# A change to a kernel

A Trainium2 kernel in Tile. Each change is traced through the code before it is run; then its result is given, and at the end why.

## The inputs

From the reference program:

~~~python
D_MODEL = 1024
BATCH = 1
SEQ = 512
DEPTH = 2
N_MIXERS = 2
N_MLA = (DEPTH + 1) // 2
N_GLA = DEPTH // 2
MLA_HEADS = 8
QK_NOPE = 128
QK_ROPE = 64
V_HEAD = 128
Q_LORA = 384
KV_LORA = 256
ROPE_THETA = 10000.0
Q_BLOCK = 128
GLA_HEADS = 4
GLA_DK = D_MODEL // 2
GLA_DV = D_MODEL
GLA_HEAD_K = GLA_DK // GLA_HEADS
GLA_HEAD_V = GLA_DV // GLA_HEADS
GATE_RANK = 16
GATE_NORMALIZER = 16.0
CHUNK = 64
D_FF = 4 * D_MODEL
EPS = 1e-6
kernel_name = "hybrid_mla_gla_sqrelu_trunk"
_drawn_inputs = setup_inputs
def setup_inputs(seed: int = 0) -> dict:
    key = jax.random.key(seed)
    ks = jax.random.split(key, 20)
    def w(k, n, fan_in, fan_out):
        return jax.random.normal(k, (n, fan_in, fan_out), jnp.float32) * (fan_in ** -0.5)
    def gain(k, shape):
        return 1.0 + 0.01 * jax.random.normal(k, shape, jnp.float32)
    x = jax.random.normal(ks[0], (BATCH, SEQ, D_MODEL), jnp.float32)
    positions = jnp.broadcast_to(jnp.arange(SEQ, dtype=jnp.int32), (BATCH, SEQ))
    gla_in_width = 2 * GLA_DK + 2 * GLA_DV + GATE_RANK
    return {
        "x": x,
        "positions": positions,
        "norm_mix": gain(ks[1], (DEPTH, D_MODEL)),
        "norm_mlp": gain(ks[2], (DEPTH, D_MODEL)),
        "mla_w_in": w(ks[3], N_MLA, D_MODEL, Q_LORA + KV_LORA + QK_ROPE),
        "mla_q_norm": gain(ks[4], (N_MLA, Q_LORA)),
        "mla_w_uq": w(ks[5], N_MLA, Q_LORA, MLA_HEADS * (QK_NOPE + QK_ROPE)),
        "mla_kv_norm": gain(ks[6], (N_MLA, KV_LORA)),
        "mla_w_ukv": w(ks[7], N_MLA, KV_LORA, MLA_HEADS * (QK_NOPE + V_HEAD)),
        "mla_w_o": w(ks[8], N_MLA, MLA_HEADS * V_HEAD, D_MODEL),
        "gla_w_in": w(ks[9], N_GLA, D_MODEL, gla_in_width),
        "gla_w_gk_up": w(ks[10], N_GLA, GATE_RANK, GLA_DK),
        "gla_b_gk": 0.1 * jax.random.normal(ks[11], (N_GLA, GLA_DK), jnp.float32),
        "gla_g_norm": gain(ks[12], (N_GLA, GLA_HEAD_V)),
        "gla_w_o": w(ks[13], N_GLA, GLA_DV, D_MODEL),
        "mlp_w_up": w(ks[14], DEPTH, D_MODEL, D_FF),
        "mlp_w_down": w(ks[15], DEPTH, D_FF, D_MODEL),
        "final_norm": gain(ks[16], (D_MODEL,)),
    }
def setup_inputs(seed=0):
    import zlib
    import numpy as np
    out = dict(_drawn_inputs(seed))
    spreads = {}
    factors = {'norm_mix': 6.273,
     'norm_mlp': 4.299,
     'mla_q_norm': 8.0,
     'mla_kv_norm': 8.0,
     'gla_b_gk': 2.922,
     'gla_g_norm': 8.0,
     'final_norm': 5.697}
    for name, (base, spread) in spreads.items():
        noise = np.random.default_rng([zlib.crc32(name.encode()), seed]).standard_normal(out[name].shape)
        drawn = base * np.exp(spread * noise) if base else spread * noise
        out[name] = __import__('jax').numpy.asarray(drawn.astype(out[name].dtype))
    for name, factor in factors.items():
        out[name] = (out[name] * factor).astype(out[name].dtype)
    return out
~~~

## The kernel

This version passes the check below. Parts that the changes do not touch are left out, as marked.

~~~python
from contextlib import ExitStack, nullcontext
from fractions import Fraction
import numpy as np
import concourse.bass as bass
import concourse.tile as tile
from concourse import mybir
from concourse._compat import with_exitstack
from concourse.masks import make_identity
F32 = mybir.dt.float32
F32R = mybir.dt.float32r
BF16 = mybir.dt.bfloat16
I32 = mybir.dt.int32
AF = mybir.ActivationFunctionType
ALU = mybir.AluOpType
AX = mybir.AxisListType
P = 128
D = 1024
S = 512
NT = S // P
ND = D // P
FF = 4096
FB = 512
TH = S // 2
MH = 8
NOPE = 128
ROPE = 64
VD = 128
QL = 384
KL = 256
GH = 4
DK = 512
HV = 256
RANK = 16
EPS = 1e-6
PACE = 1.27
Q_PART = 0.75
SCALE = (Q_PART / (NOPE + ROPE)) ** 0.5
GSCALE = 1.0 / 16.0
NEG = -1.0e30
MAGIC = 12582912.0
GAINS = ["norm_mix", "norm_mlp", "mla_q_norm", "mla_kv_norm", "gla_b_gk", "final_norm", "gla_g_norm"]
GAIN_COL = {"mix": 0, "mlp": 16, "qn": 32, "kvn": 35, "bgk": 37, "fin": 41, "gn": 49}
N_GAIN = 51
@with_exitstack
def trunk_kernel(ctx: ExitStack, tc: tile.TileContext, t_in: dict, out: bass.AP, out_row: bass.AP):
    nc = tc.nc
    PE, ACT, DVE, POOL, SP = nc.tensor, nc.scalar, nc.vector, nc.gpsimd, nc.sync
    const = ctx.enter_context(tc.tile_pool(name="const", bufs=1))
    sb = ctx.enter_context(tc.tile_pool(name="sb", bufs=1))
    count = [0]
    def uname(s):
        count[0] += 1
        return f"{s}_{count[0]}"
    BANKS = {False: {"a": 2, "b": 3, "c": 3}, True: {"b": 3, "c": 1}}
    psum = {}
    def psum_layout(paired):
        if psum:
            psum["es"].close()
        es = psum["es"] = ExitStack()
        psum["pool"] = es.enter_context(
            tc.tile_pool(name=uname("psum"), bufs=1, space=bass.MemoryType.PSUM, reuse_waits="tile")
        )
        psum["banks"] = BANKS[paired]
    def bank(tag):
        return psum["pool"].tile([P, 512], F32, tag=f"ps_{tag}", bufs=psum["banks"][tag], name=uname("ps"))
    def two_banks(tag):
        return psum["pool"].tile([P, 1024], F32, tag=f"ps_{tag}", bufs=1, name=uname("ps2"))
    def split_banks(tag):
        t = two_banks(tag)
        return [t[:, :512], t[:, 512:]]
    ctx.callback(lambda: psum["es"].close())
    psum_layout(False)
    def tmp(shape=(P, 512), dt=F32):
        return sb.tile(list(shape), dt, tag="tmp", bufs=6, name=uname("tmp"))
    def slot(tag, shape=(P, 512)):
        return sb.tile(list(shape), F32R, tag=f"set_{tag}", bufs=16, name=uname("set"))
    def both_parts():
        return sb.tile([P, 2, S], F32R, tag="set_A", bufs=8, name=uname("set"))
    def f(ap):
        return ap.bitcast(F32)
    def split(src, hi, lo, hi_eng=ACT, lo_eng=DVE, order=lambda i: i):
        if hi_eng is ACT:
            order(ACT.activation(hi, src, AF.Copy))
        else:
            hi_eng.tensor_copy(hi, src)
        lo_eng.tensor_tensor(lo, src, f(hi), ALU.subtract)
    def mm3(psum, w, x, start, stop):
        wh, wl = w
        xh, xl = x
        PE.matmul(psum, wh, xh, start=start, stop=False)
        PE.matmul(psum, wh, xl, start=False, stop=False)
        PE.matmul(psum, wl, xh, start=False, stop=stop)
    table = [None]
    def exp_set():
        table[0] = tc.keep_in_program_order(ACT.preload_act_table_set("natural_log_exp_and_others"))
    def act_e(*a, **k):
        with tc.issue_after(table[0].ins):
            return ACT.activation(*a, **k)
    ident = const.tile([P, P], F32, name="ident")
    make_identity(nc, ident)
    def tr(psum, src):
        PE.transpose(psum, src, ident[: src.shape[0], : src.shape[0]])
    def load(src, a, n):
        raw = sb.tile([P, a, n], F32, tag="wraw", bufs=2, name=uname("wraw"))
        SP.dma_start(raw, src)
        return raw
    def piece(raw, a, n, order=lambda i: i):
        hi = sb.tile([P, a, n], F32R, tag="wh", bufs=3, name=uname("wh"))
        lo = sb.tile([P, a, n], F32R, tag="wl", bufs=3, name=uname("wl"))
        split(raw, hi, lo, order=order)
        return hi, lo
    def cut(pair, *idx):
        return tuple(t[idx] for t in pair)
    rope_es = ExitStack()
    rk = rope_es.enter_context(tc.tile_pool(name="rope_keep", bufs=1, reuse_waits="tile"))
    gains = const.tile([P, N_GAIN + NT + 32], F32, name="gains")
    pos_i = gains[:, N_GAIN : N_GAIN + NT].bitcast(I32)
    invf = gains[:, N_GAIN + NT :]
    xall = const.tile([P, ND, S], F32, name="xT")
    xT = [xall[:, j] for j in range(ND)]
    x_in = t_in["x"].rearrange("(j p) t -> p j t", p=P)
    def load_x(q, j):
        q.dma_start(xall[:, j], x_in[:, j])
    eps_t = const.tile([P, 1], F32, name="eps_t")
    DVE.memset(eps_t, EPS)
    one_t = const.tile([P, 1], F32, name="one_t")
    DVE.memset(one_t, 1.0)
    ones_r = const.tile([P, P], F32R, name="ones128")
    ones128 = f(ones_r)
    DVE.memset(ones128, 1.0)
    ident_b = rk.tile([P, P], BF16, name="ident_b")
    DVE.tensor_copy(ident_b, ident)
    causal = rk.tile([P, P], BF16, name="causal")
    DVE.memset(causal, 0.0)
    POOL.affine_select(causal, causal, [[-1, P]], ALU.is_ge, NEG, base=0, channel_multiplier=1)
    def inv_tile(n, pool):
        t = pool.tile([P, P], F32R, name=f"inv{n}")
        DVE.memset(f(t), 1.0 / n)
        return t
    inv_dr = inv_tile(D, const)
    inv_d = f(inv_dr)
    RB = 32
    row_eps = rk.tile([3 * RB, 1], F32, name="row_eps")
    row_mix = rk.tile([3 * RB, 1], F32, name="row_mix")
# ... lines 145 to 147 left out
    def row_weights(name, r, v):
        t = rk.tile([P, 3 * RB], F32R, name=name)
        DVE.memset(f(t), 0.0)
        DVE.memset(f(t)[:, r * RB : (r + 1) * RB], v)
        return t
    mean_kv = row_weights("mean_kv", 0, 1.0 / KL)
    mean_q = row_weights("mean_q", 1, Q_PART / QL)
    def gcol(name, j):
        c = GAIN_COL[name] + j
        return gains[:, c : c + 1]
    def rsqrt(r, m, n, eps=eps_t):
        rows = r.shape[0]
        l = tmp((rows, n))
        act_e(l, m, AF.Ln, bias=eps)
        y0 = tmp((rows, n))
        act_e(y0, l, AF.Exp, scale=-0.5)
        a = tmp((rows, n))
        DVE.scalar_tensor_tensor(a, m, EPS if eps is eps_t else eps, y0, ALU.add, ALU.mult)
        b = tmp((rows, n))
        DVE.scalar_tensor_tensor(b, a, -0.5, y0, ALU.mult, ALU.mult)
        DVE.scalar_tensor_tensor(r, b, 1.5, y0, ALU.add, ALU.mult)
    def parts_of(acc, room):
        parts = room(), room()
        split(acc, *parts)
        return parts
    class Norm:
        def __init__(self, n_tiles, inv, gname, g0):
            self.n, self.inv, self.g, self.g0 = n_tiles, inv, gname, g0
            self.acc = None
            self.out = [None] * n_tiles
            self.parts = [None] * n_tiles
            self.copies = [None] * n_tiles
            self.seen = 0
            self.room = lambda: tmp(dt=F32R)
        def square(self, src):
            if self.seen == 0:
                self.acc = sb.tile([P, S], F32, tag="acc", bufs=2, name=uname("acc"))
                i = ACT.activation(self.acc, src, AF.Square)
            else:
                s = tmp()
                i = ACT.activation(s, src, AF.Square)
                DVE.tensor_tensor(self.acc, self.acc, s, ALU.add)
            self.seen += 1
            if self.seen == self.n:
                self.close()
            return i
        def scaled(self, j, src, order=lambda i: i):
            parts = self.parts[j] = both_parts()
            hi, lo = parts[:, 0], parts[:, 1]
            g = gcol(self.g, self.g0 + j)
            self.copies[j] = order(ACT.activation(hi, src, AF.Copy, scale=g))
            DVE.scalar_tensor_tensor(lo, src, g, f(hi), ALU.mult, ALU.subtract)
            self.out[j] = (hi, lo)
        def add(self, j, src):
            self.scaled(j, src)
            self.square(src)
        def close(self):
            self.sums = parts_of(self.acc, self.room)
        def finish(self):
            m = bank("c")
            for i in range(2):
                PE.matmul(m, self.inv, self.sums[i], start=i == 0, stop=i == 1)
            r = sb.tile([P, S], F32, tag="rstd", bufs=2, name=uname("rstd"))
            rsqrt(r, m, S)
            self.rstd = r
            return r
    def sm(n):
        return sb.tile([P, n], F32, tag="sm", bufs=10, name=uname("sm"))
    def small_rstd(ms, n, scale):
# ... lines 217 to 226 left out
        r = sb.tile([P, n], F32, tag="srstd", bufs=4, name=uname("srstd"))
# ... lines 228 to 231 left out
    def rope_turns():
        sh = (P, NT, 32)
        es = ExitStack()
        rp = es.enter_context(tc.tile_pool(name="rope", bufs=1, reuse_waits="tile"))
        def tmp(shape, dt=F32):
            return rp.tile(list(shape), dt, tag="rope", bufs=8, name=uname("rope"))
# ... lines 238 to 249 left out
        for _ in range(4):
            e = 0
            while frac * 2**e < 2048:
                e += 1
            c.append(Fraction(int(frac * 2**e), 2**e))
            frac -= c[-1]
        c = [float(v) for v in c]
        def wrap(t):
            m = part
            POOL.tensor_scalar(m, t, 1.0, MAGIC, ALU.mult, ALU.add)
            POOL.tensor_scalar(m, m, 1.0, -MAGIC, ALU.mult, ALU.add)
            POOL.tensor_tensor(t, t, m, ALU.subtract)
# ... lines 262 to 271 left out
        r = rk.tile([P, 2, NT, 32], F32, name="rope_turns")
# ... lines 273 to 279 left out
    def rope_tables(r, rx):
        tabs = rk.tile([P, 2, NT, 32], F32, name="rope_tabs")
        tc.keep_in_program_order(ACT.activation(tabs, r, AF.Sin, scale=2.0 * float(np.pi)))
        exp_set()
        tabs_q = rk.tile([P, 2, NT, 32], F32, name="rope_tabs_q")
        DVE.tensor_scalar(tabs_q, tabs, SCALE, None, ALU.mult)
        DVE.tensor_tensor(tabs, tabs, rx.unsqueeze(1).unsqueeze(3).to_broadcast([P, 2, NT, 32]), ALU.mult)
        return tabs[:, 0], tabs[:, 1], tabs_q[:, 0], tabs_q[:, 1]
    def a_type(psum, w, x, start=True, stop=True, cols=slice(None)):
        nk = len(x)
        for k in range(nk):
            mm3(psum, cut(w, slice(None), k, cols), x[k], start and k == 0, stop and k == nk - 1)
    def a_pair(psums, w, nrm):
        for k in range(ND):
            if k == 5:
                nrm.finish()
            for j in range(2):
                mm3(psums[j], cut(w[j], slice(None), k), nrm.out[k], k == 0, k == ND - 1)
    def col_chunk(w2d, c0, n):
        return load(w2d[:, c0 : c0 + n].rearrange("(k p) n -> p k n", p=P), w2d.shape[0] // P, n)
    def mla(layer, nrm, first, pools):
# ... lines 301 to 303 left out
        X = nrm.out
        (es, keep), (pre, pp) = pools
        def latent(psum, g, hi, lo, acc):
            ACT.activation(hi, psum, AF.Copy, scale=g)
            sq = tmp() if acc else f(slot("B"))
            ACT.activation(sq, psum, AF.Square)
            DVE.scalar_tensor_tensor(lo, psum, g, f(hi), ALU.mult, ALU.subtract)
            if acc:
                DVE.tensor_tensor(acc[0], acc[0], sq, ALU.add)
            else:
                acc.append(sq)
            return hi, lo
        kv_sq, q_sq = [], []
        CKV, CVL, CQ = [], [], []
        def latent_q(psum):
            j = len(CQ)
            hi, lo = (keep.tile([P, S], F32R, tag=f"cq{j}{x}", name=f"cq{j}{x}") for x in "hl")
            CQ.append(latent(psum, gcol("qn", 3 * layer + j), hi, lo, q_sq))
# ... lines 322 to 328 left out
        KH = ND // 2
        raw = sb.tile([P, ND, 256], F32, tag="wraw", bufs=2, name=uname("wraw"))
# ... lines 331 to 354 left out
        wr = sb.tile([P, ND, 2, ROPE], F32R, tag="wh", bufs=3, name="w_kr")
# ... lines 356 to 362 left out
        kr = pp.tile([P, S], F32, tag="kr", name="kr")
# ... lines 364 to 375 left out
        rows = sb.tile([3 * RB, S], F32, tag="rstd", bufs=2, name=uname("rstd"))
        rsqrt(rows, means, S, row_eps)
        raw = sb.tile([P, 2, MH, VD], F32, tag="wraw", bufs=2, name="wraw_v")
# ... lines 379 to 381 left out
        V = [[None, None] for _ in range(NT)]
        VP = []
        def evac_v(t, hf, p):
            r = cols[:, t, 0:1]
            if t == NT - 1:
                V[t][hf] = f(both_parts()[:, 0])
                ACT.activation(V[t][hf], p, AF.Copy, scale=r)
                return
            parts = both_parts()
            hi, lo = parts[:, 0], parts[:, 1]
            ACT.activation(hi, p, AF.Copy, scale=r)
            DVE.scalar_tensor_tensor(lo, p, r, f(hi), ALU.mult, ALU.subtract)
            V[t][hf] = (hi, lo)
        for t in range(NT):
            tk = slice(t * P, (t + 1) * P)
            for hf in range(2):
# ... lines 398 to 400 left out
                if (t, hf) == (1, 1):
# ... lines 402 to 404 left out
                    cols = keep.tile([P, NT, 3], F32, tag="cols", name="cols")
# ... lines 406 to 409 left out
                elif t < 2:
                    VP.append((t, hf, p))
                else:
                    evac_v(t, hf, p)
            if t == 1:
                r_kv = sb.tile([P, S], F32, tag="rstd", bufs=2, name=uname("rstd"))
                for i in range(P // RB):
                    SP.dma_start(r_kv[i * RB : (i + 1) * RB], rows[:RB])
                for j in range(2):
                    y = tmp()
                    DVE.scalar_tensor_tensor(y, pkv[j], gcol("kvn", 2 * layer + j), r_kv, ALU.mult, ALU.mult)
                    hi, lo = (keep.tile([P, S], F32R, tag=f"ckv{j}{x}", name=f"ckv{j}{x}") for x in "hl")
# ... lines 422 to 432 left out
        raw = sb.tile([P, 3, MH, ROPE], F32, tag="wraw", bufs=2, name="wraw_qr")
# ... lines 434 to 449 left out
        def project(h, tag="a"):
            if h % 4 == 0:
                raw = sb.tile([P, 3, 4, NOPE], F32, tag="wraw", bufs=2, name=uname("wraw_qn"))
# ... lines 453 to 455 left out
                raw = sb.tile([P, 2, 4, NOPE], F32, tag="wraw", bufs=2, name=uname("wraw_kn"))
# ... lines 457 to 465 left out
            for name, w, c, X_ in (("q", wn["p"], (h % 2) * P, CQ), ("k", wk["p"], (h % 4) * P, CKV)):
                p = bank(tag)
                a_type(p, w, X_, cols=slice(c, c + P))
                c0 = P if name == "q" else 0
                full = keep.tile([P, P], F32, tag=name + "f", bufs=2, name=uname(name + "f"))
                hi, lo = (keep.tile([P, S - c0], F32R, tag=name + x, bufs=2, name=uname(name + x)) for x in "hl")
                if name == "q":
                    ACT.activation(hi, p[:, c0:], AF.Copy, scale=SCALE)
                    ACT.activation(full, p[:, :P], AF.Copy, scale=SCALE)
                    DVE.scalar_tensor_tensor(lo, p[:, c0:], SCALE, f(hi), ALU.mult, ALU.subtract)
                else:
                    ACT.activation(hi, p, AF.Copy)
                    ACT.activation(full, p[:, :P], AF.Copy)
# ... lines 479 to 484 left out
        def afterwards():
            return tc.issue_after(started[0]) if started else nullcontext()
        H = ROPE // 2
        cos, sin, cos_q, sin_q = tables
        def rotate(dst, src, c, s, shape, eng=DVE):
            ma, mb = tmp(shape), tmp(shape)
            DVE.tensor_tensor(ma, src, c, ALU.mult)
            eng.tensor_tensor(mb, src, s, ALU.mult)
            DVE.tensor_tensor(dst[:, :, 0], ma[:, :, 0], mb[:, :, 1], ALU.subtract)
            DVE.tensor_tensor(dst[:, :, 1], ma[:, :, 1], mb[:, :, 0], ALU.add)
# ... lines 495 to 506 left out
        KA = keep.tile([P, S], F32R, tag="KA", name="KA")
        KB = keep.tile([P, S], F32R, tag="KB", name="KB")
# ... lines 509 to 513 left out
        HH = MH // 2
        QR = [f(slot("B", (P, 2, HH, 2, H))) for _ in range(NT)]
        QST = {}
        def rotate_q(t, g):
            rotate(
                QR[t][:, g],
                qs[t].rearrange("p (g h a c) -> p g h a c", g=2, h=HH, a=2)[:, g],
                cos_q[:, t].unsqueeze(1).unsqueeze(1).to_broadcast([P, HH, 2, H]),
                sin_q[:, t].unsqueeze(1).unsqueeze(1).to_broadcast([P, HH, 2, H]),
                (P, HH, 2, H),
                POOL if g else DVE,
            )
        def turn_q(h):
            p = bank("c")
            for t in range(NT):
                tr(p[:, t * P : (t + 1) * P], QR[t][:, h // HH, h % HH : h % HH + 2].rearrange("p h a c -> p (h a c)"))
            for r in range(2):
                own, other = slice(r * ROPE, (r + 1) * ROPE), slice((1 - r) * ROPE, (2 - r) * ROPE)
                y = QST[h + r] = slot("B")
                ACT.activation(y[own], p[own], AF.Copy)
                DVE.tensor_tensor(y[other], p[own], f(y[own]), ALU.subtract)
# ... lines 535 to 539 left out
        ap = aes.enter_context(tc.tile_pool(name="mla_attn", bufs=1, reuse_waits="tile"))
        def scores(h, q, k):
# ... lines 542 to 544 left out
            for i in (0, 2, 1, 3):
# ... lines 546 to 548 left out
                if i == 0:
                    PE.matmul(o, q[2], k[2], start=True, stop=False)
                else:
                    qk = slice(tk.start - P, tk.stop - P)
                    PE.matmul(o, q[0][:, qk], k[0][:, :n], start=True, stop=False)
                    PE.matmul(o, q[0][:, qk], k[1][:, :n], start=False, stop=False)
                    PE.matmul(o, q[1][:, qk], k[0][:, :n], start=False, stop=False)
                PE.matmul(o, QST[h][:, tk], KA[:, :n], start=False, stop=False)
                PE.matmul(o, QST[h][:, tk], KB[:, :n], start=False, stop=True)
            stats = [sb.tile([P, 4], F32, tag="stat", bufs=8, name=uname("stat")) for _ in range(NT)]
            def mask(o, m):
                DVE.tensor_tensor(o, o, m, ALU.add)
            def top(i):
                st = stats[i]
                DVE.reduce_max(st[:, 0:1], outs[i], AX.X, negate=True)
                DVE.tensor_tensor(st[:, 3:4], st[:, 0:1], cols[:, i, 1:2], ALU.mult)
            mask(both.rearrange("p (a c) -> p a c", a=4)[:, 0:4:3], causal.unsqueeze(1).to_broadcast([P, 2, P]))
# ... lines 566 to 571 left out
            for i in (0, 2, 1, 3):
                st = stats[i]
                e = ap.tile([P, (i + 1) * P], F32, tag=f"pr{i}", bufs=1, name=uname("pr"))
# ... lines 575 to 581 left out
        O = [None] * MH
        def turn(probs):
            PT = []
            for js in ((0,), (1,), (2, 3)):
                p = bank("c")
                c, cols = 0, []
                for j in js:
                    cols.append(slice(c, c + S - j * P))
                    for i in range(j, NT):
                        tr(p[:, c : c + P], probs[i][:, j * P : (j + 1) * P])
                        c += P
                last = cols.pop() if js[-1] == NT - 1 else None
                n = cols[-1].stop
                hi = ap.tile([P, n], F32R, tag=f"PTh{js[0]}", bufs=1, name=uname("PTh"))
                lo = ap.tile([P, n], F32R, tag=f"PTl{js[0]}", bufs=1, name=uname("PTl"))
# ... lines 597 to 599 left out
                if last:
                    full = ap.tile([P, P], F32, tag="PTf", bufs=1, name=uname("PTf"))
# ... lines 602 to 604 left out
        def values(h, PT):
            o = bank("c")
            for j in range(NT):
                vs = slice((h % 4) * VD, (h % 4 + 1) * VD)
                if j < NT - 1:
                    mm3(o[:, j * P :], cut(V[j][h // 4], slice(None), vs), PT[j], j == 0, False)
                else:
                    PE.matmul(o[:, j * P :], V[j][h // 4][:, vs], PT[j], start=False, stop=True)
            hi, lo = slot("B"), slot("B")
            ACT.activation(hi, o, AF.Copy)
            DVE.tensor_tensor(lo, o, f(hi), ALU.subtract)
            O[h] = (hi, lo)
        probs = scores(0, *proj[0])
        turn_q(2)
        for h in range(MH):
# ... lines 620 to 630 left out
            PT = turn(probs)
# ... lines 632 to 637 left out
    def out_start(w2d, X, n):
        raw = col_chunk(w2d, 0, 256)
        w = [piece(raw[:, :, j * P : (j + 1) * P], ND, P) for j in range(2)]
        ps_ = [bank("a"), bank("a")]
        def mms(ks):
            for k in ks:
                for j in range(2):
                    mm3(ps_[j], cut(w[j], slice(None), k), X[k], k == 0, k == ND - 1)
        mms(range(n))
        return ps_, lambda: mms(range(n, ND))
    def out_proj(w2d, X, nxt, begun=None):
        for c in range(4):
            if c == 0:
                ps_, rest = begun or out_start(w2d, X, 0)
                rest()
            else:
                raw = col_chunk(w2d, c * 256, 256)
                w = [piece(raw[:, :, j * P : (j + 1) * P], ND, P) for j in range(2)]
# ... lines 656 to 662 left out
    def mlp(layer, nrm, tag, nxt, final=False):
        w_up, w_dn = t_in["mlp_w_up"][layer], t_in["mlp_w_down"][layer]
        X = nrm.out
        NB = FF // FB
        es = ExitStack()
        fast = es.enter_context(tc.tile_pool(name=f"fast{layer}", bufs=1, reuse_waits="tile"))
        def up():
            hid = []
            for c in range(2):
# ... lines 672 to 674 left out
                if c == 0:
                    a_pair(ps_, w, nrm)
                else:
                    for j in range(2):
                        a_type(ps_[j], w[j], X)
# ... lines 680 to 689 left out
        def down(b, hid):
            for c in range(2):
                src = w_dn[b * FB : (b + 1) * FB, c * 512 : (c + 1) * 512].rearrange("(k p) n -> p k n", p=P)
                if c == 0 and b < NB - 1:
                    raw = fast.tile([P, 4, 512], F32, tag="raw", name=uname("raw"))
                    SP.dma_start(raw, src)
                else:
                    raw = load(src, 4, 512)
                for g in range(2):
                    w = piece(raw[:, :, g * 256 : (g + 1) * 256], 4, 256)
                    for j in range(2):
# ... lines 701 to 704 left out
                        if b == NB - 1:
                            nxt.add(m, xT[m])
                        yield
        def down_final(b, hid):
            W = []
# ... lines 710 to 724 left out
            for t in (2, 3):
                tk = slice(t * P, (t + 1) * P)
                ps_ = [bank("ac"[t % 2]) for _ in range(2)]
                for c in range(2):
                    for j in range(4):
                        PE.matmul(ps_[c][:, j * P : (j + 1) * P], xT[c * 4 + j][:, tk], ident, start=j == 0, stop=False, is_transpose=True, skip_group_check=True)
                    for k in range(4):
                        w, x = cut(hid[k], slice(None), tk), W[c * 4 + k]
                        for n, (a, b_) in enumerate(((w[0], x[0]), (w[0], x[1]), (w[1], x[0]))):
                            PE.matmul(ps_[c], a, b_, start=False, stop=k == 3 and n == 2, skip_group_check=True)
                    if (t, c) == (2, 0):
                        nxt.mean()
# ... lines 737 to 740 left out
        KH = ND // 2
        def comb():
            return fast.tile([P, KH, 256], F32, tag="comb", bufs=4, name=uname("comb"))
        quad = {}
        def quadrants():
# ... lines 746 to 758 left out
            for name, t in (("T2", t2), ("T3", t3), ("T1", t1), ("T4", t4)):
                parts = fast.tile([P, KH, 2, TH], F32R, tag=name, name=uname(name))
                split(t, parts[:, :, 0], parts[:, :, 1])
                quad[name] = [parts[:, k] for k in lead]
        def up_fast(b, others):
# ... lines 764 to 767 left out
            def product(t, a, q, start):
                w = piece(a, KH, 256)
                for j in range(2):
                    o = t[:, j * 512 : (j + 1) * 512]
                    for k in range(KH):
                        wh, wl = cut(w, slice(None), k, slice(j * P, (j + 1) * P))
                        x = quad[q][k]
                        PE.matmul(o.rearrange("p (h t) -> p h t", h=2), wh, x, start=start and k == 0, stop=False, skip_group_check=True)
                        PE.matmul(o[:, :TH], wl, x[:, 0], start=False, stop=k == KH - 1, skip_group_check=True)
            def parts(t):
                v = t.rearrange("p (j h t) -> p h j t", j=2, h=2)
                return v[:, 0], v[:, 1]
            def by_tile(v):
                return v.rearrange("p (j t) -> p j t", j=2)
            def total(t, term=None):
                high, low = parts(t)
                r = tmp()
                if term is None:
                    ACT.activation(by_tile(r), low, AF.Copy)
                else:
                    DVE.tensor_tensor(by_tile(r), low, by_tile(term), ALU.add)
                DVE.tensor_tensor(by_tile(r), high, by_tile(r), ALU.add)
                return r
            def finish(c, half, tk):
                c3 = by_tile(c)
                DVE.scalar_tensor_tensor(c3, c3, 0.0, nrm.rstd[:, tk].unsqueeze(1).to_broadcast([P, 2, TH]), ALU.max, ALU.mult)
                ACT.activation(c, c, AF.Square)
                for j in range(2):
                    hi, lo = halves[2 * half + j]
                    split(c3[:, j], hi[:, tk], lo[:, tk])
            z, y = two_banks("z"), two_banks("y")
            product(z, a11, "11", True)
            others(1)
            p1 = total(z)
            s1, s2 = comb(), comb()
            DVE.tensor_tensor(s1, a21, a22, ALU.add)
            DVE.tensor_tensor(s2, s1, a11, ALU.subtract)
            product(y, a12, "21", True)
            c11 = total(y, p1)
            product(z, s2, "T2", False)
# ... lines 808 to 810 left out
            s4 = comb()
            with tc.issue_after(quad["hid"]) if b == 1 else nullcontext():
                DVE.tensor_tensor(s4, a12, s2, ALU.subtract)
                DVE.tensor_tensor(a21, a11, a21, ALU.subtract)
            product(z, a21, "T3", False)
            v = total(z)
            y = two_banks("y")
            product(y, s1, "T1", True)
            others(1)
            c22 = total(y, v)
# ... lines 821 to 831 left out
        for b in range(NB):
            if b + 1 < NB:
                tiles = down(b, hid)
                def others(n):
                    for _ in range(n):
                        next(tiles)
# ... lines 838 to 840 left out
            if final:
                psum_layout(False)
                down_final(b, hid)
            else:
                for _ in down(b, hid):
                    pass
    def gla(layer, nrm, vtag, ytag):
# ... lines 848 to 850 left out
        X = nrm.out
        es = ExitStack()
        gp = es.enter_context(tc.tile_pool(name="gla", bufs=1, reuse_waits="tile"))
        def b_type(c0, hf, done):
            banks = [bank("b"), bank("b"), bank("b"), bank("ac"[hf])]
            def mms(w, kk, k, t):
                xk = cut(X[k], slice(None), slice(t * P, (t + 1) * P))
                mm3(banks[t], xk, cut(w, slice(None), kk), k == 0, k == ND - 1)
            for kc in range(2):
# ... lines 860 to 862 left out
                for g in range(2):
                    w = piece(raw[:, 2 * g : 2 * g + 2], 2, 512)
                    k0 = kc * 4 + g * 2
                    if k0 + 2 < ND:
                        for kk in range(2):
                            for t in range(NT):
                                mms(w, kk, k0 + kk, t)
                            yield
                    else:
                        for t in range(NT):
                            for kk in range(2):
                                mms(w, kk, k0 + kk, t)
                            done(t, banks[t])
                            if t % 2:
                                yield
        G = {}
        def g_done(hf):
            G[hf] = gp.tile([P, NT, 2, HV], F32, tag="g", bufs=1, name=f"g{hf}")
            def done(t, p):
                s = G[hf][:, t]
                with tc.high_priority():
                    tc.keep_in_program_order(
                        ACT.activation(s.rearrange("p a b -> p (a b)"), p, AF.Silu, scale=rtok[:, t : t + 1])
                    )
                    if t == NT - 1:
                        exp_set()
                if t == NT - 1:
                    gdone.add(hf)
            return done
        qk = {}
        def proj_qk(c):
            raw = col_chunk(w_in, c * 256, 256)
            w = [piece(raw[:, :, j * P : (j + 1) * P], ND, P) for j in range(2)]
            ps_ = [bank("b" if c == 2 else "a") for _ in range(2)]
            if c == 0:
                a_pair(ps_, w, nrm)
            for j in range(2):
# ... lines 900 to 902 left out
                if c < 2:
                    t = gp.tile([P, NT, 192], F32, tag="q", bufs=3, name=f"q{2 * c + j}")
                    p3, r3 = (v.rearrange("p (t c) -> p t c", t=NT) for v in (p, nrm.rstd))
                    DVE.scalar_tensor_tensor(t[:, :, :P], p3, float(P) ** -0.5, r3, ALU.mult, ALU.mult)
                else:
                    t = gp.tile([P, 2 * S], F32, tag="qk", bufs=2, name=f"qk{2 * c + j}")
                    DVE.tensor_tensor(t[:, S:], p, nrm.rstd, ALU.mult)
                qk[2 * c + j] = t
                yield
        for _ in proj_qk(0):
            pass
# ... lines 914 to 917 left out
        rtok = sb.tile([P, NT], F32, tag="rtok", name="rtok")
# ... lines 919 to 922 left out
        wa = sb.tile([P, ND, 3, 2, RANK], F32R, tag="wl", bufs=3, name="wa")
# ... lines 924 to 941 left out
        DVE.tensor_tensor(av[R2 : 2 * R2], ay[R2 : 2 * R2], f(av[R2 : 2 * R2]), ALU.subtract)
        vdone, gdone = set(), set()
        V = [[None, None] for _ in range(NT)]
        def v_done(hf):
            def done(t, p):
                hi, lo = slot(vtag), slot(vtag)
                r = rtok[:, t : t + 1]
                ACT.activation(hi, p, AF.Copy, scale=r)
                DVE.scalar_tensor_tensor(lo, p, r, f(hi), ALU.mult, ALU.subtract)
                V[t][hf] = (hi, lo)
                if t == NT - 1:
                    vdone.add(hf)
            return done
        B = {}
        def gates(h):
            p = bank("c")
            PE.matmul(p, wg[:, h * P : (h + 1) * P], av, start=True, stop=True)
            bcol = gcol("bgk", 4 * layer + h)
            l = tmp()
            ACT.activation(l, p, AF.Abs, bias=bcol)
            m_ = tmp()
            DVE.tensor_scalar(m_, p, bcol, 0.0, ALU.add, ALU.min)
            act_e(l, l, AF.Exp, scale=-1.0)
            act_e(l, l, AF.Ln, bias=one_t)
            T = gp.tile([P, 2 * S], F32, tag="T", bufs=3, name=uname("T"))
            DVE.tensor_tensor(T[:, :S], m_, l, ALU.subtract)
            n = S
            c = 0
            D_ = {}
            while n >= 4:
                D_[S // n] = T[:, c : c + n]
                if n > 4:
                    pair_ = T[:, c : c + n].rearrange("p (n a) -> p n a", a=2)
                    DVE.tensor_tensor(T[:, c + n : c + n + n // 2], pair_[:, :, 0], pair_[:, :, 1], ALU.add)
                c += n
                n //= 2
            act_e(T[:, :c], T[:, :c], AF.Exp, scale=GSCALE)
            B[h] = D_
        A_of = [gp.tile([P, S], F32, tag=f"A{i}", name=f"A{i}") for i in range(2)]
        for A in A_of:
            POOL.memset(A, 0.0)
        AT = {}
        def levels(h):
            q, both, T, A = qk[h], qk[4 + h], B[h], A_of[h % 2]
            qd, k = both[:, :S], both[:, S:]
            at = AT[h] = {}
            def crossing(m):
                v = both[:, m : 2 * S - m].rearrange("p (a x) -> p a x", a=2)
                return v.rearrange("p a (n c) -> p a n c", c=m)[:, :, ::2]
            def grow(m):
                if m == 1:
                    DVE.tensor_tensor(qd.rearrange("p (t c) -> p t c", t=NT), q[:, :, :P], T[1].rearrange("p (t c) -> p t c", t=NT), ALU.mult)
                    return
                g = m // 2
                v = crossing(g)
                d = T[g].rearrange("p (n a) -> p a n", a=2)
                DVE.tensor_tensor(v, v, d.unsqueeze(3).to_broadcast([P, 2, S // m, g]), ALU.mult)
            def two_tiles(k, moving, evacuate):
                for t0 in (0, 2):
                    p = bank("c")[:, :384].rearrange("p (t c) -> p t c", t=2)
                    for t in (t0, t0 + 1):
                        PE.matmul(p[:, t - t0], k[:, t * P : (t + 1) * P], moving[:, t], start=True, stop=True)
                    evacuate(p, A.rearrange("p (t c) -> p t c", t=NT)[:, t0 : t0 + 2])
            def pairs():
                grow(1)
                later = qd.rearrange("p (t n a) -> p t n a", t=NT, a=2)[:, :, :, 1]
                ACT.activation(q[:, :, P:], later, AF.Copy)
                def evacuate(p, a):
                    DVE.copy_predicated(a, ident_i.unsqueeze(1).to_broadcast([P, 2, P]), p[:, :, :P])
                    odd = a.rearrange("p t (n b) -> p t n b", b=2)[:, :, :, 1]
                    DVE.copy_predicated(odd, mask_1.unsqueeze(1).to_broadcast([P, 2, 64]), p[:, :, P:])
                return lambda: two_tiles(k, q, evacuate)
# ... lines 1014 to 1021 left out
                def evacuate(p, a):
                    g = P // (4 * m)
                    a4 = a.rearrange("p t (g c) -> p t g c", g=g)
                    p4 = p.rearrange("p t (g c) -> p t g c", g=g)
                    for i, c in ((1, 0), (2, 3), (3, 5)):
                        w = (4 - i) * m
                        mask = masks[m][:, :, :w].unsqueeze(1).to_broadcast([P, 2, g, w])
                        DVE.copy_predicated(a4[:, :, :, i * m :], mask, p4[:, :, :, c * m : c * m + w])
                return lambda: two_tiles(k, q, evacuate)
            def halves(m):
                e = gp.tile([P, 2, 256], F32, tag="E", bufs=1, name=uname("E"))
                ACT.activation(e.rearrange("p a (n c) -> p a n c", c=m), crossing(m), AF.Copy)
                def products():
                    p = bank("c")[:, :256]
                    n2 = 64 // m
                    for g in range(2):
                        sl = slice(g * P, (g + 1) * P)
                        PE.matmul(p[:, sl], e[:, 1, sl], e[:, 0, sl], start=True, stop=True)
                    pg = p.rearrange("p (g r c) -> p r g c", g=2, c=m)
                    Ag = A.rearrange("p (g b c) -> p b g c", b=2, c=P)
# ... lines 1042 to 1045 left out
                    if m == 64:
                        AD = tuple(gp.tile([P, NT, P], F32R, tag=x, bufs=2, name=uname(x)) for x in ("ADh", "ADl"))
                        split(A.rearrange("p (t c) -> p t c", t=NT), *AD)
                        for t in range(NT):
                            at[(t, t)] = cut(AD, slice(None), t)
                return products
            def turned():
                at["D"] = gp.tile([P, NT], F32, tag="D", bufs=2, name=uname("D"))
                DVE.tensor_copy(at["D"], T[P])
                e = gp.tile([P, 2 * S], F32R, tag="T", bufs=3, name=uname("qd"))
                at["q"] = e[:, : S - P], e[:, S : 2 * S - P]
                split(qd[:, P:], *at["q"])
                def products():
                    p = bank("c")[:, : S - P]
                    for i in range(NT - 1):
                        tr(p[:, i * P : (i + 1) * P], k[:, i * P : (i + 1) * P])
                    at["k"] = tuple(gp.tile([P, S - P], F32R, tag=x, bufs=2, name=uname(x)) for x in ("kth", "ktl"))
                    split(p, *at["k"])
                return products
            yield pairs
            for grown, level in (
                ((2,), lambda: fours(2)),
# ... lines 1068 to 1071 left out
            ):
                def stage(grown=grown, level=level):
                    for m in grown:
                        grow(m)
                    return level()
                yield stage
        Y = [None] * ND
        def head_values(h):
            vs = slice((h % 2) * HV, (h % 2 + 1) * HV)
            return [cut(V[j][h // 2], slice(None), vs) for j in range(NT)]
        def tile_of(pair, i):
            return cut(pair, slice(None), slice(i * P, (i + 1) * P))
        def states(h):
            at, v = AT[h], head_values(h)
            first, last = bank("c"), bank("c")
            sums = [first[:, :HV], first[:, HV:], last[:, :HV]]
            for i, o in enumerate(sums):
                mm3(o, tile_of(at["k"], i), v[i], True, True)
            at["S"] = []
            for i, o in enumerate(sums):
                if i:
                    s = tmp((P, HV))
                    DVE.tensor_tensor(s, o, decayed, ALU.add)
                    o = s
                if i < NT - 2:
                    decayed = tmp((P, HV))
                    ACT.activation(decayed, o, AF.Copy, scale=at["D"][:, i + 1 : i + 2])
                parts = gp.tile([P, 2, HV], F32R, tag="S", bufs=3, name=uname("S"))
                split(o, parts[:, 0], parts[:, 1])
                at["S"].append((parts[:, 0], parts[:, 1]))
        def add(h, i, w, x, start, stop):
            for n, (a, b_) in enumerate(((w[0], x[0]), (w[0], x[1]), (w[1], x[0]))):
                PE.matmul(AT[h]["o"][i], a, b_, start=start and n == 0, stop=stop and n == 2, skip_group_check=True)
        def own_tiles(h):
            at, v = AT[h], head_values(h)
            banks = [bank(tag) for tag in ("bb", "bc", "aa", "bb")[h]]
            at["o"] = [banks[i // 2][:, (i % 2) * HV : (i % 2 + 1) * HV] for i in range(NT)]
            for i in range(NT):
                add(h, i, at[(i, i)], v[i], i % 2 == 0, i == 0)
        def past(h):
            at, hf = AT[h], h // 2
            at["ms"] = sb.tile([P, NT], F32, tag="gms", bufs=2, name=uname("gms"))
            for i in range(NT):
                if i:
                    add(h, i, tile_of(at["q"], i - 1), at["S"][i - 1], False, True)
                if i % 2:
                    for r in (i - 1, i):
                        sq = tmp((P, HV))
                        ACT.activation(sq, at["o"][r], AF.Square, accum_out=at["ms"][:, r : r + 1])
                        g = G[hf][:, r, h % 2, :]
                        DVE.tensor_tensor(g, at["o"][r], g, ALU.mult)
        def head_norm(h):
            r = small_rstd(AT[h]["ms"], NT, 1.0 / HV)
            for i in range(NT):
                g = G[h // 2][:, i, h % 2, :]
                if i % 2:
                    ACT.activation(g, g, AF.Copy, scale=r[:, i : i + 1])
                else:
                    DVE.tensor_scalar(g, g, r[:, i : i + 1], 0.0, ALU.mult, ALU.add)
        def gather(h):
            hf = h // 2
            for c in range(2):
                p = bank("c")
                for i in range(NT):
                    tr(p[:, i * P : (i + 1) * P], G[hf][:, i, h % 2, c * P : (c + 1) * P])
                hi, lo = slot(ytag), slot(ytag)
                gn = gcol("gn", 2 * layer + c)
                ACT.activation(hi, p, AF.Copy, scale=gn)
                DVE.scalar_tensor_tensor(lo, p, gn, f(hi), ALU.mult, ALU.subtract)
                Y[2 * h + c] = (hi, lo)
        def proj():
            parts = {
                "v": lambda: b_type(2 * DK, 0, v_done(0)),
                "g": lambda: b_type(2 * DK + D, 0, g_done(0)),
                "q": lambda: proj_qk(1),
                "k": lambda: proj_qk(3),
                "V": lambda: b_type(2 * DK, 1, v_done(1)),
                "G": lambda: b_type(2 * DK + D, 1, g_done(1)),
            }
            for c in "vgqkVG":
                for _ in parts[c]():
                    yield 2 if c in "qk" else 1
        def heads():
            for h in (0, 2):
                while any(i not in qk for i in (h, h + 1, 4 + h, 5 + h)):
                    yield
                late = None
                for two in zip(levels(h), levels(h + 1)):
                    for stage in two:
                        products = stage()
                        if late:
                            late()
                        late = products
                        yield
                late()
                yield
                while h // 2 not in vdone:
                    yield
                def run(*stages):
                    for stage, r in stages:
                        stage(r)
                        yield
                yield from run((states, h), (own_tiles, h), (states, h + 1))
                while h // 2 not in gdone:
                    yield
                yield from run((own_tiles, h + 1), (past, h))
                if h == 0:
                    gates(2)
                yield from run((past, h + 1))
                if h == 0:
                    gates(3)
                yield from run((head_norm, h), (head_norm, h + 1))
                if h:
                    begun.append(out_start(w_o, Y, 4))
                yield from run((gather, h), (gather, h + 1))
        begun = []
        gates(0)
        for _ in rest:
            pass
        gates(1)
        main, side = proj(), heads()
        pace = 0.0
        for units in main:
            pace += PACE * units
            while pace >= 1:
                next(side, None)
                pace -= 1
        for _ in side:
            pass
        es.close()
        return Y, begun[0]
    raw0 = sb.tile([P, ND, 256], F32, tag="wraw", bufs=2, name="wraw_ckv")
    src0 = t_in["mla_w_in"][0][:, QL : QL + KL].rearrange("(k p) n -> p k n", p=P)
    def load_part(k0, k1):
        SP.dma_start(raw0[:, k0:k1], src0[:, k0:k1])
# ... lines 1207 to 1220 left out
    for _ in range(9):
        PE.matmul(warm[:, :P], ones128, ones128, start=True, stop=True)
    w0 = []
    for k0, k1 in ((0, 1), (1, 2), (2, 4), (4, 6), (6, 8)):
# ... lines 1225 to 1229 left out
    for name in ("mla_keep", "mla_pre"):
        pool_es = ExitStack()
        mla_pools.append((pool_es, pool_es.enter_context(tc.tile_pool(name=name, bufs=1, reuse_waits="tile"))))
# ... lines 1233 to 1237 left out
    ident_i = const.tile([P, P], I32, name="ident_i")
    DVE.tensor_copy(ident_i, ident)
    def block_mask(name, m, blocks, group):
        n = P // group
        t = tmp((P, n, blocks, m))
        POOL.memset(t, 1.0)
        POOL.affine_select(t, t, [[-group, n], [-m, blocks], [0, m]], ALU.is_ge, 0.0, base=0, channel_multiplier=1)
        POOL.affine_select(t, t, [[group, n], [m, blocks], [0, m]], ALU.is_ge, 0.0, base=m - 1, channel_multiplier=-1)
        mk = const.tile([P, n, blocks * m], I32, name=name)
        POOL.tensor_copy(mk, t.rearrange("p n b c -> p n (b c)"))
        return mk
    mask_1 = block_mask("mask1", 1, 1, 2).rearrange("p n c -> p (n c)")
    masks = {m: block_mask(f"mask{m}", m, 3, 4 * m) for m in (2, 8)}
    n_mix1 = Norm(ND, inv_dr, "mix", ND)
    psum_layout(True)
    mlp(0, n_mlp0, "B", n_mix1)
    psum_layout(False)
# ... lines 1255 to 1257 left out
    class Final:
        def __init__(self):
            self.es = ExitStack()
            self.out = None
        def add(self, m):
            if self.out is None:
                pool = self.pool = self.es.enter_context(tc.tile_pool(name="fin", bufs=1, reuse_waits="tile"))
                self.out = [pool.tile([P, 2, TH], F32, tag=f"o{c}", name=f"o{c}") for c in range(ND // 2)]
                self.gain = pool.tile([P, D], F32, name="fin_gain")
                SP.dma_start(self.gain, t_in["fin_row"].to_broadcast([P, D]))
                DVE.tensor_scalar(self.gain, self.gain, -0.5, None, ALU.mult)
            src = xT[m][:, :TH]
            if m == 0:
                self.acc = sb.tile([P, TH], F32, tag="acc", bufs=2, name=uname("acc"))
                ACT.activation(self.acc, src, AF.Square)
            else:
                sq = tmp((P, TH))
                ACT.activation(sq, src, AF.Square)
                DVE.tensor_tensor(self.acc, self.acc, sq, ALU.add)
                if m == ND - 1:
                    self.sums = parts_of(self.acc, lambda: tmp((P, TH), F32R))
            ACT.activation(self.out[m // 2][:, m % 2], src, AF.Copy, scale=gcol("fin", m))
        def mean(self):
            self.ms = bank("b")[:, :TH]
            for i in range(2):
                PE.matmul(self.ms, inv_dr, self.sums[i], start=i == 0, stop=i == 1)
        def finish(self):
            r = sb.tile([P, TH], F32, tag="rstd", bufs=2, name=uname("rstd"))
            rsqrt(r, self.ms, TH)
            o_out = out.rearrange("(j p) t -> p j t", p=P)
            for c in range(ND // 2):
                y = self.out[c]
                for j in range(2):
                    DVE.tensor_tensor(y[:, j], y[:, j], r, ALU.mult)
                SP.dma_start(o_out[:, 2 * c : 2 * c + 2], y)
        def row(self, t, c, p):
            first, second = slice(0, 512), slice(512, D)
            if c == 0:
                self.y = self.pool.tile([P, D], F32, tag=f"row{t}", name=f"fin_row{t}")
# ... lines 1297 to 1312 left out
            for eng, q, cs in ((ACT, ACT, slice(0, 256)), (DVE, SP, slice(256, D))):
                if eng is ACT:
                    ACT.activation(y[:, cs], y[:, cs], AF.Copy, scale=r)
                else:
                    DVE.tensor_scalar(y[:, cs], y[:, cs], r, None, ALU.mult)
                q.dma_start(o[:, cs], y[:, cs])
    fin = Final()
    psum_layout(True)
    mlp(1, n_mlp1, "B", fin, True)
    fin.es.close()
_INS = [
# ... lines 1324 to 1326 left out
_INV_FREQ = [
# ... lines 1328 to 1336 left out
def build(nc, shapes):
    args = {}
    for name, (shape, dt) in shapes.items():
        args[name] = nc.dram_tensor(f"in_{name}_dram", shape, dt, kind="ExternalInput").ap()
    o = nc.dram_tensor("out_0_dram", (D, TH), F32, kind="ExternalOutput").ap()
    o_row = nc.dram_tensor("out_1_dram", (TH, D), F32, kind="ExternalOutput").ap()
    with tile.TileContext(nc) as tc:
        trunk_kernel(tc, args, o, o_row)
def layout(inputs):
    arrs = {n: np.ascontiguousarray(inputs[n]) for n in _INS}
    arrs["x"] = np.ascontiguousarray(np.asarray(inputs["x"])[0].T)
    gains = np.concatenate([np.asarray(inputs[n]).reshape(-1, P) for n in GAINS]).T
    positions = np.ascontiguousarray(np.asarray(inputs["positions"]).reshape(NT, P).T)
    inv_freq = np.array([[float.fromhex(v) for v in _INV_FREQ]] * P, dtype=np.float32)
    arrs["gains"] = np.ascontiguousarray(np.concatenate([gains, positions.view(np.float32), inv_freq], axis=1))
    arrs["fin_row"] = np.ascontiguousarray(np.asarray(inputs["final_norm"]).reshape(1, D))
    return arrs
def kernel(**inputs):
    import concourse.bacc as _bacc
    from concourse.bass_utils import run_bass_kernel_spmd as _run
    nc = _bacc.Bacc("TRN2", target_bir_lowering=False, num_devices=1)
    arrs = layout(inputs)
    build(nc, {n: (a.shape, mybir.dt.from_np(a.dtype)) for n, a in arrs.items()})
    r = _run(nc, [{f"in_{n}_dram": a for n, a in arrs.items()}], core_ids=[0])
    o = r.results[0]
    return np.ascontiguousarray(np.concatenate([o["out_0_dram"].T, o["out_1_dram"]]))[None]
~~~

## The check

Each version is built for the chip and then run in the instruction-level simulator with its race detector on. The run must end, and the outputs must be finite and agree with the reference within bounds. A version can fail by a data race, a semaphore race, a deadlock, NaN or inf, wrong values, a read of memory that it has not written, or a refusal by the build. The simulator fills memory that was never written with NaN and refuses most reads of bytes that still belong to an earlier tile. Tile gives a tile its slot at its first write; tiles of one tag take their slots in the order in which the code first writes them, while other ready work may be reordered; a deadlock over slots is found when the kernel is built. The race detector takes semaphore waits and drains, with what follows from them, as order. Queue order serves between TensorE's matmuls and transposes, except in the row-tile case below; on another engine it does not order a compute instruction's write after an earlier compute instruction's read, whatever the distance. It also counts as data races, when nothing orders them, two engines on one PSUM bank and 32-partition quadrant, reads included; two matmuls from different row tiles of one tiling mode into one bank and quadrant; and two Pool instructions in which different Q7 cores both read or both write the same 16 partitions, the cores being counted from each operand's start partition. A wait on an engine's compute instruction covers its earlier compute instructions. Most reads of SBUF or PSUM bytes last written under another tensor's name are refused, padding included.

## Change 1, to the kernel above

~~~diff
--- before.py
+++ after.py
@@ -1109,11 +1109,13 @@
             for i in range(NT):
                 add(h, i, at[(i, i)], v[i], i % 2 == 0, i == 0)
         def past(h):
+            at = AT[h]
+            for i in range(1, NT):
+                add(h, i, tile_of(at["q"], i - 1), at["S"][i - 1], False, True)
+        def gated(h):
             at, hf = AT[h], h // 2
             at["ms"] = sb.tile([P, NT], F32, tag="gms", bufs=2, name=uname("gms"))
             for i in range(NT):
-                if i:
-                    add(h, i, tile_of(at["q"], i - 1), at["S"][i - 1], False, True)
                 if i % 2:
                     for r in (i - 1, i):
                         sq = tmp((P, HV))
@@ -1171,15 +1173,16 @@
                     for stage, r in stages:
                         stage(r)
                         yield
-                yield from run((states, h), (own_tiles, h), (states, h + 1))
-                while h // 2 not in gdone:
-                    yield
-                yield from run((own_tiles, h + 1), (past, h))
                 if h == 0:
+                    yield from run((states, 0), (own_tiles, 0), (states, 1), (own_tiles, 1), (past, 0), (gated, 0))
                     gates(2)
-                yield from run((past, h + 1))
-                if h == 0:
+                    yield from run((past, 1), (gated, 1))
                     gates(3)
+                else:
+                    yield from run((states, 2), (own_tiles, 2), (past, 2), (states, 3))
+                    while 1 not in gdone:
+                        yield
+                    yield from run((gated, 2), (own_tiles, 3), (past, 3), (gated, 3))
                 yield from run((head_norm, h), (head_norm, h + 1))
                 if h:
                     begun.append(out_start(w_o, Y, 4))
~~~

### Trace

1. The hunks.
   - Hunk 1 splits `past(h)`. The new `past` only adds the state products into `AT[h]["o"]` for i = 1..3. `gated(h)` allocates `at["ms"]` (tag gms, 2 bufs), squares each `o[r]` on ACT and multiplies `G[hf][:, r, h % 2, :]` in place on DVE.
   - Hunk 2 rewrites the schedule in `heads()`. For h == 0 the order is states 0, own_tiles 0, states 1, own_tiles 1, past 0, gated 0, gates(2), past 1, gated 1, gates(3). For h == 2 it is states 2, own_tiles 2, past 2, states 3, the `gdone` loop, gated 2, own_tiles 3, past 3, gated 3. The loop `while h // 2 not in gdone` no longer exists for h == 0.

2. Hunk 1, operands. Hunk 1, operands: `at["S"][i - 1]` for i = 1, 2, 3 are the three pairs that `states` appends. In bank 0, `own_tiles` issues start at i = 0, and tile 1 adds without start. In bank 1 the start is at i = 2. The past adds use start=False, and stop comes on n == 2. `own_tiles(h)` is traced before `past(h)` in both branches, so each accumulation still begins with its own start. The order within each bank is unchanged, and all of these are TensorE instructions. This part closes.

3. Tag S, 3 bufs. Each `states` writes three parts. In the h == 0 branch states 0 is followed by own_tiles 0 and states 1. States 1 is traced before past 0, so its parts need slots whose readers, past(0), come later in the trace. The old order was states 0, own_tiles 0, states 1, own_tiles 1, past 0, so this is the same trace order. The waiting copies of head 1 do not stand in front of anything past(0) needs, apart from engine order, which the scheduler may arrange. For head 2, past 2 now precedes states 3, which only eases it.

4. The removed wait. Question: what did `while h // 2 not in gdone` guard for h == 0? `gdone.add(hf)` runs in `done` only at t == NT - 1, after the Silu activation that writes `G[hf][:, t]` has been traced. `gated(0)` reads `G[0][:, r, 0, :]` for r = 0..3. Tile draws dependencies from accesses already traced, so those Silu writes must precede gated(0) in the trace. Only the pace of the two generators decides that now.

5. The main generator's units. `b_type` has kc in 0..1 and g in 0..1. The first three weight pieces yield twice each (kk = 0, 1), and the last yields after t = 1 and after t = 3. That is 8 yields of 1 unit. The order "vgqkVG" puts v in units 1–8 and g in units 9–16. In g, t = 0 and 1 are done at unit 15, and t = 2 and 3 at unit 16. So `gdone` gets 0 during the `next` that delivers unit 16.

6. The side generator's steps. It first needs qk 0, 1, 4, 5. Tiles 0 and 1 come from `proj_qk(0)`. Tiles 4 and 5 are c = 2, which `proj()` does not contain, so they belong to `rest`, exhausted before the loop (its definition is left out). Nothing in the printed code holds head 0 back.
   - Levels: `pairs`, then the list with `((2,), fours(2))` and four left-out lines. `grow(m)` must run for 2, 4, ..., 128. The printed workers are `fours(2)`, `fours` for mask 8, `halves` with m up to 64, and `turned`. With one entry per line this gives 5 entries and 6 stages per head, interleaved over two heads: 12 yields.
   - Step 13 is the final `late()`.
   - Step 14 is states 0, provided 0 is in vdone. That was set at unit 8, when only 10 steps had run.
   - Step 15 is own_tiles 0, 16 states 1, 17 own_tiles 1, 18 past 0 and 19 gated 0.

7. Meeting of the two. After n units, floor(1.27 n) steps have run.
   - n = 11: 13.97, step 13.
   - n = 12: 15.24, steps 14 and 15.
   - n = 13: 16.51, step 16.
   - n = 14: 17.78, step 17.
   - n = 15: 19.05, steps 18 and 19.
   
   So gated(0) is traced after unit 15, when only `done(0)` and `done(1)` of g have been called. The margin is 0.05 of a step, far above floating-point rounding in 15 additions.

8. Check against the old text. Its step 17 met the `gdone` loop at unit 14 and spun on steps 17, 18 and 19. At unit 16 (20.32) step 20 went on. The loop was therefore active in the passing version, not a formality.

9. What gated(0) does there. `G[0]` exists from `gp.tile(... tag="g", bufs=1)`, made when `g_done(0)` was called, and its slot is assigned by Silu for t = 0. For i = 1, r = 0 and 1 are written. For i = 3, `DVE.tensor_tensor(g, at["o"][r], g, ALU.mult)` takes r = 2 and 3 as input. No traced instruction has written those columns of `G[0]`. The Silu writes of t = 2, 3 come one unit later, are ordered after this read, and would then overwrite the products. The simulator either finds NaN fill there or bytes still belonging to an earlier tile. Both are refused as such a read.

10. Could the build lock first? own_tiles(0) takes two "b" banks, freed by Silu of g's t = 0 and 1, both traced already. own_tiles(1) takes a "b" and a "c" bank; the third "b" belongs to g's t = 2 and frees after Silu(2). Silu(2) now waits for gated(0)'s DVE op on r = 2. That op waits for past(0), which uses only head 0's banks, S parts and `at["q"]`. None of these needs own_tiles(1) unless TensorE is fixed in trace order, and other ready work may be reordered. No cycle is shown.

11. `gated(1)` and gates(2). Step 20 falls at unit 16 with Silu(2) and Silu(3) traced, so gated(1) at step 21 finds all of its `G[0][:, r, 1, :]` written. Only gated(0) is early.

12. The h == 2 branch. The `gdone` loop on 1 precedes gated 2 and gated 3, so G[1] is whole. past 2 uses no G. own_tiles 2 takes "aa". The two gms buffers and the reads by `head_norm` are unaffected.

13. Weighing. The riskiest place is the dropped wait. By the count of steps, gated(0) reads columns 2 and 3 of G[0] before their Silu. Two further level stages hidden in the omitted lines would push gated(0) to step 21, unit 17, and save it; the powers of two and the four omitted lines speak for exactly five entries. If the read were somehow let through, the values would be wrong as well, but the unwritten read is met first. The forecast is a refused read of memory not yet written.

Verdict before the run: it reads memory that it has not written, or goes out of bounds (chance of passing: 6 in 100).

### Result

The version read memory that it had not written, or went out of bounds.

~~~text
RuntimeError: Attempt to read data for sbuf tensor g0_5407 (id: 847) accessed memory that's potentially conflicting with
  - T4_521_2355 (line 760, id: 451)
~~~

## Trying a fix

Step 9, on the count of step 7, found this: `g0_5407` (id 847) is `G[0]`, whose columns 2 and 3 `gated(0)` reads before Silu writes them. Those bytes still belong to `T4_521_2355` (id 451), made by `fast.tile` at line 760 in `quadrants`.

~~~diff
--- before.py
+++ after.py
@@ -1175,5 +1175,8 @@
                         yield
                 if h == 0:
-                    yield from run((states, 0), (own_tiles, 0), (states, 1), (own_tiles, 1), (past, 0), (gated, 0))
+                    yield from run((states, 0), (own_tiles, 0), (states, 1), (own_tiles, 1), (past, 0))
+                    while 0 not in gdone:
+                        yield
+                    yield from run((gated, 0))
                     gates(2)
                     yield from run((past, 1), (gated, 1))
~~~

`gated(0)` now follows all four Silu writes: step 19 spins at unit 15, and step 20 runs it at unit 16. `past(1)`, `gated(1)` and both `head_norm` calls follow it. The remaining risk is `own_tiles(1)`, traced at unit 14 with one "b" and one "c" bank; its "b" waits for Silu of t = 2, which no longer waits for `gated(0)`. The failing version already got through the build with that order, so a slot cycle is unlikely. Chance of passing: 90 in 100.

The patched version passed the check.

The pass confirms that `gated(0)` needed all four Silu writes of `G[0]` traced first; the patched version was not run on a chip. The patch cures the fault and holds back no more than `gated(0)` and the stages after it, giving up the change's free run there. The step numbers in the forecast rest on left-out level lines, and the pass does not prove them. The `h == 2` branch already has its loop.

## Why change 1 failed

The rule comes from the check's description: most reads of bytes that still belong to an earlier tile are refused. Tile orders a read only after writes already traced. Before the change, `while h // 2 not in gdone` kept the gate product of head 0 behind them.

A chip would be harmed too (not run), by the code's own order: the product uses stale bytes, and the later Silu overwrites it.

The trace in hindsight. The forecast was right, and by the true cause: steps 4 to 9 decided it.

Step 10's "freed by Silu of g's t = 0 and 1, both traced already" holds where `gated(0)` is traced, after unit 15, but is false for `own_tiles(0)` itself: steps 6 and 7 put it at step 15, unit 12, before those Silus are traced. The finding does not rest on it.

Step 6 inferred five list entries from left-out lines. The failing run supports an early read, and the patched version's pass supports the missing wait, but neither prints that count. The message settles step 9's either-or: the bytes belonged to an earlier tile. Step 10's worry of a build lock did not come true in either run.

To carry over. When a change removes a loop that holds one generator back for another in a Tile kernel, count both generators' yields against the pace and check that each read of the shared tile is traced after the writes of the bytes it reads.
